# A change to a kernel

A Trainium2 kernel in raw Bass. Each change is traced through the code before it is run; then its result is given, and at the end why.

## The inputs

From the reference program:

~~~python
D_MODEL = 1024
BATCH = 1
SEQ = 256
DEPTH = 1
DEC_BATCH = 8
DEC_SEQ = 1
PAST_LEN = 2048
PAGE_SIZE = 128
HG_HEADS = 8
HG_KEY = 128
HG_VAL = D_MODEL // HG_HEADS
HG_KW = HG_HEADS * HG_KEY
HG_VW = HG_HEADS * HG_VAL
HG_CHUNK = 32
POOL_WINDOWS = (2, 4, 8, 16)
POOL_GROUPS = 4
POOL_W = D_MODEL
POOL_GW = POOL_W // POOL_GROUPS
POOL_BUF = 15
N_EXPERTS = 32
TOP_K = 4
D_FF = D_MODEL
SWIGLU_LIMIT = 7.0
SWIGLU_ALPHA = 1.702
MOE_BLOCK = 128
PLE_DIM = 256
EPS = 1e-6
IN_COLS = 2 * HG_KW + 2 * HG_VW + POOL_W + 2 * D_MODEL
kernel_name = "hgrn2_pool_gated_moe_ple_step"
_drawn_inputs = setup_inputs
def setup_inputs(seed: int = 0) -> dict:
    key = jax.random.key(seed)
    ks = iter(jax.random.split(key, 32))
    def nrm(shape, scale):
        return scale * jax.random.normal(next(ks), shape, jnp.float32)
    def gain(shape):
        return 1.0 + nrm(shape, 0.05)
    return {
        "x_prompt": nrm((BATCH, SEQ, D_MODEL), 1.0),
        "x_sample": nrm((DEC_BATCH, DEC_SEQ, D_MODEL), 1.0),
        "p_prompt": nrm((DEPTH, BATCH, SEQ, PLE_DIM), 1.0),
        "p_sample": nrm((DEPTH, DEC_BATCH, DEC_SEQ, PLE_DIM), 1.0),
        "state_hgrn": nrm((DEPTH, DEC_BATCH, HG_HEADS, HG_KEY, HG_VAL), 0.5),
        "state_pool": nrm((DEPTH, DEC_BATCH, POOL_BUF, POOL_W), 1.0),
        "g_mix": gain((DEPTH, D_MODEL)),
        "w_in": nrm((DEPTH, D_MODEL, IN_COLS), D_MODEL ** -0.5),
        "hg_lb_logits": nrm((DEPTH + 1, HG_KW), 0.1),
        "hg_norm": gain((DEPTH, HG_VAL)),
        "w_pool": nrm((DEPTH, POOL_GROUPS, POOL_GW, POOL_GW), POOL_GW ** -0.5),
        "pool_scale": gain((DEPTH, POOL_W)),
        "w_out": nrm((DEPTH, D_MODEL, D_MODEL), D_MODEL ** -0.5),
        "g_ffn": gain((DEPTH, D_MODEL)),
        "w_router": nrm((DEPTH, D_MODEL, N_EXPERTS), D_MODEL ** -0.5),
        "b_router": nrm((DEPTH, N_EXPERTS), 0.01),
        "w_gate": nrm((DEPTH, N_EXPERTS, D_MODEL, D_FF), D_MODEL ** -0.5),
        "b_gate": nrm((DEPTH, N_EXPERTS, D_FF), 0.01),
        "w_up": nrm((DEPTH, N_EXPERTS, D_MODEL, D_FF), D_MODEL ** -0.5),
        "b_up": nrm((DEPTH, N_EXPERTS, D_FF), 0.01),
        "w_down": nrm((DEPTH, N_EXPERTS, D_FF, D_MODEL), D_FF ** -0.5),
        "b_down": nrm((DEPTH, N_EXPERTS, D_MODEL), 0.01),
        "g_ple": gain((DEPTH, D_MODEL)),
        "w_ple_gate": nrm((DEPTH, D_MODEL, D_MODEL), D_MODEL ** -0.5),
        "w_ple_proj": nrm((DEPTH, PLE_DIM, D_MODEL), PLE_DIM ** -0.5),
        "g_final": gain((D_MODEL,)),
    }
def setup_inputs(seed=0):
    import zlib
    import numpy as np
    out = dict(_drawn_inputs(seed))
    spreads = {}
    factors = {'b_gate': 8.0, 'b_up': 8.0, 'b_down': 8.0, 'g_ple': 7.31}
    for name, (base, spread) in spreads.items():
        noise = np.random.default_rng([zlib.crc32(name.encode()), seed]).standard_normal(out[name].shape)
        drawn = base * np.exp(spread * noise) if base else spread * noise
        out[name] = __import__('jax').numpy.asarray(drawn.astype(out[name].dtype))
    for name, factor in factors.items():
        out[name] = (out[name] * factor).astype(out[name].dtype)
    return out
~~~

## The kernel

This version passes the check below. Parts that the changes do not touch are left out, as marked.

~~~python
from contextlib import ExitStack
import numpy as np
import concourse.bass as bass
from concourse import mybir
F32 = mybir.dt.float32
I32 = mybir.dt.int32
U32 = mybir.dt.uint32
ALU = mybir.AluOpType
ACT = mybir.ActivationFunctionType
AX_X = mybir.AxisListType.X
P = 128
D = 1024
SEQ = 256
NS = 8
T = SEQ + NS
TS = (P, P, NS)
NT = len(TS)
ORD = (2, 0, 1)
KD = D // P
H = 8
CH = 32
NCH = SEQ // CH
WINDOWS = (2, 4, 8, 16)
BUF = 15
NE = 32
TOPK = 4
CAP = 64
NBLK = -(-T // CAP)
NTAB = NBLK * NE + 2
LIMIT = 7.0
ALPHA = 1.702
EPS = 1e-6
FAR = 4096.0
HALF = 512
PLE = 256
GRAN = 2048
NGRAN = 3 * D * D // (P * GRAN)
# ... lines 38 to 43 stand in the diff
            ("u", 4096), ("u", 4608), ("gb", 6144), ("gb", 6656)]
NSLOT = 4
def bank_jobs():
    jobs = []
    def chunk(kind, n, pair, drains):
        for t in range(2):
            jobs.append(((kind, n, t), 2 * pair + t, drains[t]))
    jobs += [(("hT", 0, 0), 0, "a"), (("lb",), 7, "v"), (("hT", 0, 1), 1, "v")]
    jobs += [(("hT", 1, 0), 2, "a"), (("hT", 1, 1), 3, "v"), (("hT", 2, 0), 4, "v")]
    for kind, drain in (("q", "v"), ("f", "a")):
        for h in range(H):
            jobs.append(((kind, h), h % 4, drain))
    jobs.append((("gf",), 5, "v"))
    chunk("v", 0, 0, "av")
    jobs += [(("v", "s", j), 4, "v") for j in range(4)]
    chunk("v", 1, 1, "av")
    jobs.append((("os",), 7, "v"))
    jobs += [(("gT", c), c % 4, "v") for c in range(KD)]
    jobs += [(("gaT", c), c % 4, "a") for c in range(4)]
    for n in range(4):
        jobs.append((("score", n // 2, n % 2), 5 + n % 3, "v"))
    for n in range(4):
        jobs.append((("kT", n // 2, n % 2), 5 + (n + 1) % 3, "a"))
    jobs += [(("gaT", c), c % 4, "a") for c in range(4, KD)]
    for n in range(4):
        jobs += [(("dS", n // 2, n % 2, c), 4 + c, "v") for c in range(4)]
        jobs += [(("uT", c), c % 4, "a") for c in (2 * n, 2 * n + 1)]
    jobs += [(("o", t, half), 4 + 2 * t + half, "v") for t in range(2) for half in range(2)]
    jobs += [(("gbT", c), c % 3, "a") for c in range(4)]
    jobs += [(("ur", half), 6 + half, "a") for half in range(2)]
    jobs += [(("bo",), 3, "v")]
# ... lines 75 to 92 left out
def build(nc, x_prompt, x_sample, p_prompt, p_sample, state_hgrn, state_pool, g_mix, w_in,
# ... lines 94 to 99 left out
    drain_count, before = {}, {}
    seen, last = {"a": 0, "v": 0}, {}
    for name, bank, e in jobs:
        seen[e] += 1
        drain_count[name] = seen[e]
        before[name] = last.get(bank)
        last[bank] = name
    with ExitStack() as ctx:
# ... lines 108 to 110 left out
        bank = [ctx.enter_context(nc.psum_tensor(f"bank{n}", [P, HALF], F32)) for n in range(8)]
        at = [0]
# ... lines 113 to 132 left out
        BAND = take(4 * (144 + P))
# ... lines 134 to 182 left out
        sums = [view(BAND, 544).rearrange("p (k t) -> p k t", k=2),
                view(G0 + KD * (T + 16), 544).rearrange("p (k t) -> p k t", k=2)]
# ... lines 185 to 203 left out
        y_sb = sig_sb = view(G12 + D, D)
        g_sb = actT = view(TMP, D)
        u_sb = act_sb = view(G0, D)
        comb = view(BAND, T)
# ... lines 208 to 218 left out
        small.at = 0
# ... lines 220 to 297 left out
        s_mixed = sem("combined_slice_added_to_turned_x")
# ... lines 299 to 358 left out
        def _(sp):
# ... lines 360 to 377 left out
            def load_experts(i, e, split=False):
                for at_ in range(2 * NGRAN * PER - (2 if split else 0)):
# ... lines 380 to 416 left out
            for at_ in range(19, 2 * NGRAN * PER):
# ... lines 418 to 421 left out
            with sp.Fori(1, PAIRS // PER - 1) as q:
                load_experts(PER * q, 2 * PER * q)
            load_experts(PAIRS - PER, NE - 2 * PER, split=True)
            for j in range(2):
                for one in range(2):
                    at_ = 2 * NGRAN * PER - 2 + one
                    sp.wait_ge(s_used, 2 * NGRAN * (PAIRS - PER) + at_ + 3)
                    done = s_gr[at_ % RING] if j else s_half[one]
                    sp.dma_start(gran[at_ % RING][:, j, :], source(at_, NE - 2 * PER)[:, j, :]).then_inc(done, 16)
# ... lines 431 to 433 left out
            with sp.If(more > 0):
                with sp.Fori(1, NBLK) as b:
                    with sp.Fori(0, PAIRS // PER) as q:
                        load_experts(b * PAIRS + PER * q, 2 * PER * q)
# ... lines 438 to 440 left out
        def _(pool):
# ... lines 442 to 523 left out
            def finish(r1):
# ... lines 525 to 529 left out
                for t, first, n, parts_ in ((0, 12, 1, 2), (2, 14, 3, 1), (1, 16, 4, 3)):
                    s = stat[lanes(t), first:first + 1]
                    pool.wait_ge(s_sqf, 6 * r1 + n)
                    step(pool.tensor_scalar(s, s, EPS, None, ALU.add))
                    for c in range(1, parts_):
                        more_ = stat[lanes(t), first + c:first + c + 1]
# ... lines 536 to 544 left out
        def _(pe):
# ... lines 546 to 703 left out
            for t in range(2):
                for half in range(2):
# ... lines 706 to 708 left out
                    for j in range(4):
                        h = 4 * half + j
                        pe.matmul(job_bank(name)[:, j * P:(j + 1) * P],
                                  score[:, 2 * t + half, j * P:(j + 1) * P], v[:, t, h * P:(h + 1) * P],
                                  start=(j == 0), stop=True, skip_group_check=True)
                    wait_drained(pe, ("dS", t, half, 3))
                    for j in range(4):
                        h = 4 * half + j
                        for c in range(4):
                            n = 4 * t + c
                            if n > 0:
                                ins = pe.matmul(job_bank(name)[CH * c:CH * c + CH, j * P:(j + 1) * P],
                                                qh[:, h, n * CH:(n + 1) * CH], state[n][:, h, :], start=False, stop=True,
                                                skip_group_check=True, tile_position=(0, CH * c))
# ... lines 723 to 796 left out
            def every_other(k):
                first = 2 * P * (k // 2) + k % 2
                return slice(first, first + 2 * P - 1, 2)
# ... lines 800 to 812 left out
            def logits(out, t, ks):
                for k in ks:
                    for c in (0, 32)[:1 if t < 2 else 2]:
                        ins = pe.matmul(out[c:c + TS[t], t * NE:(t + 1) * NE], hT[:, k, toks(t)], wr[:, k, :],
                                        start=(k == 0), stop=(k == KD - 1), skip_group_check=True)
# ... lines 818 to 842 left out
            def rank(t, lhs, rows, s, start, stop):
                return pe.matmul(bank[4][rows, t * NE:(t + 1) * NE], lhs, msk[lanes(s), s, :], start=start, stop=stop,
                                 skip_group_check=True)
            def count(s, start, stop):
                return pe.matmul(bank[4][0:8, 3 * NE:4 * NE], ones[lanes(s), 0:8], msk[lanes(s), s, :], start=start,
                                 stop=stop, skip_group_check=True)
            rank(0, before_t, slice(0, P), 0, True, True)
            rank(1, ones, slice(0, P), 0, False, False)
            rank(2, ones, slice(0, P), 0, False, False)
            for c in (0, 32):
                rank(2, before_t[0:NS, 0:NS], slice(c, c + NS), 2, False, False)
            count(0, False, False)
            count(2, False, False)
            keep_warm(1, bank[5])
            pe.wait_ge(s_rt, 2)
            rank(1, before_t, slice(0, P), 1, False, True)
            rank(2, ones, slice(0, P), 1, False, True)
            fill_done(count(1, False, True), ("rank",))
            keep_warm(2, bank[5])
            def turn_weights():
                pe.wait_ge(s_rt, 4)
                begin(("wT",))
                for t in range(NT):
                    for r in range(4):
                        ins = pe.matmul(bank[5][r * NE:(r + 1) * NE, toks(t)], wdn[lanes(t), t, :],
                                        ident[lanes(t), lanes(t)], start=True, stop=True, tile_position=(0, r * NE))
                fill_done(ins, ("wT",))
            def down_bias(k):
                rows = slice(k // 4 * NE, (k // 4 + 1) * NE)
                pe.matmul(bank[2 + k % 4][:, 0:T], bias_dd[rows, (k % 4) * P:(k % 4 + 1) * P], wT[rows, :], start=True,
                          stop=False, skip_group_check=True, tile_position=(rows.start, 0))
# ... lines 874 to 880 stand in the diff
                    begin(("pT", k))
                    for t in range(NT):
                        ins = pe.transpose(job_bank(("pT", k))[:, toks(t)], ptok[lanes(t), t, k * P:(k + 1) * P],
                                           ident[lanes(t), lanes(t)])
                    fill_done(ins, ("pT", k))
            GATE, UP, AT, XG, Y, CT = bank[0:2], bank[2:4], bank[4:6], bank[6:8], bank[0:2], bank[7]
            def hp(one):
                return slice(CAP * one, CAP * one + CAP)
            def gather(ks, signal=None):
                for k in ks:
                    for t in range(2):
                        ins = pe.matmul(XG[k // 4][:, (k % 4) * P:(k % 4 + 1) * P], h2[:, t, every_other(k)], oh[:, t, :],
                                        start=(k % 4 == 0 and t == 0), stop=False, skip_group_check=True)
                        if signal and k % 4 == 0 and t == 0:
                            ins.then_inc(signal, 1)
            def gather_samples(halves_=range(2)):
                for k in range(4):
                    for c in halves_:
                        rows = slice(32 * c, 32 * c + NS)
                        ins = pe.matmul(XG[c][:, k * P:(k + 1) * P], h2[rows, 2, every_other(4 * c + k)], oh[rows, 2, :],
                                        start=False, stop=True, skip_group_check=True, tile_position=(32 * c, 0))
                        if k == 3:
                            ins.then_inc(s_xg, 1)
            def turn_half(out, src, c, signal=None):
                for j in range(4):
                    k = 4 * c + j
                    ins = pe.transpose(out[c][:, j * P:(j + 1) * P], src[:, every_other(k)], ident)
                    if signal and k == 0:
                        ins.then_inc(signal, 1)
                return ins
            def project(t, n):
                name = ("pp", t, n)
                begin(name)
                for k in range(2):
                    for j in ((n,) if t < 2 else range(4)):
                        ins = pe.matmul(piece(("pp", t, j)), pT[k][:, toks(t)], wproj[:, k, cols(t, j)],
# ... lines 917 to 923 stand in the diff
                        at_ = 2 * NGRAN * n + 8 * m + 2 * g + one
                        if isinstance(i0, int) and i0 == 0 and at_ in early:
                            pe.wait_ge(s_early[at_], 16)
                            yield early[at_]
                        elif isinstance(i0, int) and i0 == 0:
                            place = place_of(at_)
                            pe.wait_ge(s_gr[place], 16 if at_ <= 16 else 16 * ((at_ - 19) // RING + 2))
                            yield gran[place]
                        else:
                            pe.wait_ge(s_gr[at_ % RING], i0 * (16 * 2 * NGRAN // RING) + 16 * ((at_ - 19) // RING + 2))
                            yield gran[at_ % RING]
                def products(m, out, src, first, steps=range(4)):
                    for g in steps:
                        if m == 2 and g % 2 == 0:
                            pe.wait_ge(s_aTs, 2 * i + g // 2 + 1)
                        if opening and m == 0 and g == 2:
                            gather(range(4, KD))
                            gather_samples((1,))
                            keep_warm(2, bank[5])
                        if m == 0 and g == 2:
# ... lines 944 to 950 stand in the diff
                            pe.wait_ge(s_mixed, 8 * (i + 1))
                            project(2, 0)
                        if project_tiles and m == 1:
                            for half in ((), (0,), (1, 2), (3,))[g]:
                                project(half // 2, half % 2)
                        halved = last and (m, g) == (2, 3)
                        if halved:
                            w = [gran[(2 * NGRAN * PER - 2 + one) % RING] for one in range(2)]
                            for one in range(2):
                                pe.wait_ge(s_half[one], 16)
                        else:
                            w = list(granules(m, g))
                        for j in range(2):
                            if halved and j == 1:
                                w = list(granules(m, g))
                            k = 2 * g + j
                            for c in range(2):
                                if halved and j == 1 and c == 1:
                                    ins.then_inc(s_yh, 1)
                                for one in range(2):
                                    ins = pe.matmul(out[c][hp(one), :],
                                                    src[:, k * P + CAP * one:k * P + CAP * one + CAP],
                                                    w[one][:, j, halves(c)], start=(first and k == 0),
                                                    stop=(k == KD - 1))
                                    if m == 1 and k == 0 and c == 0 and one == 0:
                                        ins.then_inc(s_used, 1)
                                    if j == 1 and c == 1 and not (g == 3 and one == 1):
                                        ins.then_inc(s_used, 1)
                    return ins
                def biases(rs, n_esel):
# ... lines 981 to 985 left out
                def next_gate_steps():
                    biases(range(2), i + 2)
                    for g in range(3):
                        if g != 1:
                            pe.wait_ge(s_xe, 2 * i + 3 + g // 2)
                        w = list(granules(0, g, n + 1))
                        for j in range(2):
                            k = 2 * g + j
                            for c in range(2):
                                for one in range(2):
                                    ins = pe.matmul(GATE[c][hp(one), :],
                                                    xT_e[:, k * P + CAP * one:k * P + CAP * one + CAP],
                                                    w[one][:, j, halves(c)], start=False, stop=False)
                                    if j == 1 and c == 1:
                                        ins.then_inc(s_used, 1)
                if opening:
                    for name in (("lg", 0), ("lg", 1), ("xq", 0, 0), ("x1", 1, 0)):
                        wait_drained(pe, name)
                    pe.wait_ge(ld["bias"], 64)
                    biases(range(4), i + 1)
                    pe.wait_ge(s_xe, 1)
                elif alone:
                    pe.wait_ge(s_xe, 2 * i + 1)
                    pe.wait_ge(s_mixed, 8 * (i + 1))
                    biases(range(4), i + 1)
                products(0, GATE, xT_e, False, range(0 if opening or alone else 3, 4)).then_inc(s_gate, 1)
                if not (opening or alone):
                    pe.wait_ge(s_mixed, 8 * (i + 1))
                    biases(range(2, 4), i + 1)
                products(1, UP, xT_e, False).then_inc(s_up, 1)
# ... lines 1016 to 1022 stand in the diff
                    gather_samples((0,))
                pe.wait_ge(s_actr, i + 1)
                pe.wait_ge(s_mixed, 8 * (i + 1))
                if project_tiles:
                    wait_drained(pe, ("pp", 1, 1))
                for c in range(2):
                    turn_half(AT, act_sb, c, s_used if last else None).then_inc(s_aT, 1)
                pe.wait_ge(s_ohw, i + 1)
                for t in range(NT):
                    ins = pe.transpose(CT[:, toks(t)], ohw[lanes(t), t, :], ident[lanes(t), lanes(t)])
                ins.then_inc(s_cT, 1)
                products(2, Y, actT, True).then_inc(s_y, 1)
                pe.wait_ge(s_c, i + 1)
                if not last:
                    gather(range(4, KD), s_used)
                    gather_samples((1,))
# ... lines 1039 to 1049 stand in the diff
                    mix(range(4), (2, 3, 4, 5, 6, 7, 0, 1))
                    pe.wait_ge(s_ys, 2 * i + 2)
                    mix(range(4, KD), (2, 3, 4, 5, 6, 7, 0, 1))
                    finish("")
                else:
                    pe.wait_ge(s_ys, 2 * i + 2)
                    if not alone:
                        next_gate_steps()
# ... lines 1058 to 1064 stand in the diff
                        pe.wait_ge(s_mixed, 8 * (i + 1) + k - 3)
                        mix((k,), (2, 3, 4, 5, 2, 3, 4, 5))
            def finish(r):
                blocks = NBLK if r else 1
                def turn_back(t):
                    pe.wait_ge(s_mixed, 8 * (blocks * PAIRS + 1))
                    for half in range(2):
                        name = ("xr" + r, t, half)
                        begin(name)
                        for j in range(4):
                            ins = pe.transpose(job_bank(name)[lanes(t), j * P:(j + 1) * P], xt[:, 4 * half + j, toks(t)], ident)
                        fill_done(ins, name)
                def gate(t, half):
                    name = ("pg" + r, t, half)
                    begin(name)
                    for k in range(KD):
                        for n in ((half,) if t < 2 else range(4)):
                            ins = pe.matmul(gate_piece(r, t, n), xT[:, k, toks(t)], gran[k // 2][:, k % 2, gate_cols(t, n)],
                                            start=(k == 0), stop=(k == KD - 1))
                            if k == KD - 1:
                                fill_done(ins, ("pg" + r, t, n))
                def first_gate(ks):
                    for k in ks:
                        if k % 2 == 0:
                            pe.wait_ge(s_ple[k // 2], 32 if r else 16)
                        pe.wait_ge(s_xTk, (KD if r else 0) + k + 1)
                        if k == 0:
                            pe.wait_ge(s_mixed, 8 * (NBLK * PAIRS + 1) if r else 8 * PAIRS + 2)
                        for half in range(2):
                            name = ("pg" + r, 0, half)
                            if k == 0:
                                begin(name)
                            ins = pe.matmul(gate_piece(r, 0, half), xT[:, k, toks(0)],
                                            gran[k // 2][:, k % 2, gate_cols(0, half)],
                                            start=(k == 0), stop=(k == KD - 1))
                            if k == KD - 1:
                                fill_done(ins, name)
                first_gate(range(4))
                turn_back(0)
                first_gate(range(4, 6))
                turn_back(2)
                turn_back(1)
                first_gate(range(6, KD))
                gate(2, 0)
                gate(1, 0)
                gate(1, 1)
                gate(1, 2)
            pe.wait_ge(s_oh, 1)
            pe.wait_ge(s_h2s, 1)
            pe.wait_ge(s_h2l, 1)
            for t in range(2):
                wait_drained(pe, ("xq", 1, t))
# ... lines 1117 to 1124 stand in the diff
            pair(PAIRS - PER, 1, last=True)
            more = pe.value_load(flag)
            with pe.If(more > 0):
                pe.wait_ge(s_out, 64)
                pe.wait_ge(s_oh, PAIRS + 1)
                gather(range(KD))
                gather_samples()
                with pe.Fori(1, NBLK) as b:
                    with pe.Fori(0, PAIRS // PER) as q:
                        for n in range(PER):
                            pair(b * PAIRS + PER * q, n, alone=True)
                pe.wait_ge(s_xe, 2 * NBLK * PAIRS + 2)
                finish("2")
        @block.scalar
        def _(act):
            def copy_out(name, dst, src):
                wait_filled(act, name)
                drain_done(act.activation(dst, src, ACT.Copy), name)
            def turned(tag, dst, tiles=range(NT)):
                for t in tiles:
                    for half in range(2 if t < 2 else 1):
                        name = (tag, t, half)
                        if drainer[name] == "a":
                            turned_bank(name, dst, copy_out)
            chain = [0]
            def rms(s, n, done, lane=0):
                act.wait_ge(s_act, chain[0])
                act.activation(s, s, ACT.Sqrt, bias=eps[lane:lane + s.shape[0]], scale=1.0 / n).then_inc(done, 1)
            def sum_squares(src, dst, s):
                chain[0] += 1
# ... lines 1155 to 1269 left out
                            stat[32:32 + NS, 16 + h:17 + h])
            rms(stat[32:32 + NS, 16:24], P, s_osq, 32)
            def pool_gate(blocks):
                for c in blocks:
                    name = ("gbT", c)
                    wait_filled(act, name)
                    drain_done(act.activation(gbT[:, c, :], job_bank(name)[:, 0:T], ACT.Sigmoid), name)
            pool_gate(range(4))
            for half in range(2):
                name = ("ur", half)
                copy_out(name, urows[:, halves(half)], job_bank(name)[0:BUF + NS, :])
            pool_gate(range(4, KD))
            squares(lambda t: h2[:, t, :], 1, (2, 0))
            act.wait_ge(s_rows, 4)
            act.activation(h2[32:32 + NS, 2, :], h2[0:NS, 2, :], ACT.Copy).then_inc(s_h2s, 1)
            squares(lambda t: h2[:, t, :], 1, (1,))
            act.wait_ge(s_rinv, 1)
            act.activation(h2[:, 1, :], x[:, 1, :], ACT.Copy, scale=stat[:, 5:6]).then_inc(s_h2l, 1)
            act.activation(stat[:, 31:32], eps, ACT.Exp)
            act.wait_ge(s_rt, 3)
            act.activation(exw, exw, ACT.Exp).then_inc(s_rta, 1)
            def rows_in(i, c):
                act.wait_ge(s_xg, 2 * i + c + 1)
                for k in range(4 * c, 4 * c + 4):
                    ins = act.activation(xT_e[:, k * P:(k + 1) * P], bank[6 + c][:, (k % 4) * P:(k % 4 + 1) * P], ACT.Copy,
                                         scale=gffn[:, k:k + 1])
                ins.then_inc(s_xe, 1)
            def projected(t, n):
                name = ("pp", t, n)
                copy_out(name, pps[t][lanes(t), cols(t, n)], piece(name))
            def times_gain(pairs, done):
# ... lines 1301 to 1312 stand in the diff
                    for n in range(4):
                        projected(2, n)
                    for t in range(2):
                        for n in range(2):
                            projected(t, n)
                if last:
                    times_gain(PAIRS - 1, s_xTg)
                if not last:
                    rows_in(i + 1, 0)
                act.wait_ge(s_cT, i + 1)
                act.activation(comb, bank[7][:, 0:T], ACT.Copy).then_inc(s_c, 1)
                if last:
                    act.wait_ge(s_yh, 1)
                    act.activation(y_sb[:, halves(0)], bank[0][:, :], ACT.Copy).then_inc(s_yhs, 1)
                else:
                    act.wait_ge(s_y, i + 1)
                    act.activation(y_sb[:, halves(0)], bank[0][:, :], ACT.Copy).then_inc(s_ys, 1)
                    rows_in(i + 1, 1)
            def finish(r):
                first = 3 if r else 0
                def sum_x(t):
                    wait_drained(act, ("xr" + r, t, 1))
                    if t != ORD[1]:
                        act.wait_ge(s_sq3, first + (0, 2, 1)[t])
                    act.activation(sq[lanes(t)], xo[lanes(t), t, :], ACT.Square, scale=1.0 / 32,
                                   accum_out=stat[lanes(t), 8 + t:9 + t]).then_inc(s_sq3, 1)
                def gated(t, n):
                    name, c = ("pg" + r, t, n), (32 * n if t == 2 else 0)
                    wait_filled(act, name)
                    act.wait_ge(s_r3, (4 if r else 0) + (1, 3, 4)[t])
                    drain_done(act.activation(pgs[lanes(t), t, gate_cols(t, n)], gate_piece(r, t, n), ACT.Sigmoid,
                                              scale=stat[c:c + TS[t], 8 + t:9 + t]), name)
                def sum_final(t, n, c):
                    w = gate_cols(t, n) if t < 2 else slice(0, D)
                    nth = 6 * (1 if r else 0) + (0, 3, 2)[t] + n
                    act.wait_ge(s_xfin, nth + 1)
                    if (t, n) == (0, 0):
                        act.wait_ge(s_sq3, first + 3)
                    else:
                        act.wait_ge(s_sqf, nth)
                    act.activation(sq[lanes(t), w], xo[lanes(t), t, w], ACT.Square, scale=1.0 / 32,
                                   accum_out=stat[lanes(t), c:c + 1]).then_inc(s_sqf, 1)
                if r:
                    times_gain(NBLK * PAIRS, s_xTk)
                for t in (0, 2, 1):
                    sum_x(t)
                gated(0, 0)
                gated(0, 1)
                for n in range(4):
                    gated(2, n)
                for n in range(2):
                    sum_final(0, n, 12 + n)
                sum_final(2, 0, 14)
                gated(1, 0)
                sum_final(1, 0, 16)
                gated(1, 1)
                sum_final(1, 1, 17)
                gated(1, 2)
                sum_final(1, 2, 18)
                act.wait_ge(s_fin, 3 * (1 if r else 0) + 3)
                act.wait_ge(s_xog, (1 if r else 0) + 1)
# ... lines 1374 to 1381 stand in the diff
            finish("")
            more = act.value_load(flag)
            with act.If(more > 0):
                act.wait_ge(s_out, 64)
                rows_in(PAIRS, 0)
                rows_in(PAIRS, 1)
                with act.Fori(1, NBLK) as b:
                    with act.Fori(0, PAIRS) as e:
                        pair(b * PAIRS + e)
                finish("2")
        @block.vector
        def _(dve):
            chain = [0]
            def step(ins):
                chain[0] += 1
                ins.then_inc(s_dve, 1)
                dve.wait_ge(s_dve, chain[0])
            def copy_out(name, dst, src):
                wait_filled(dve, name)
                drain_done(dve.tensor_copy(dst, src), name)
            def turned(tag, dst, tiles=range(NT)):
                for t in tiles:
                    for half in range(2 if t < 2 else 1):
                        name = (tag, t, half)
                        if drainer[name] == "v":
                            turned_bank(name, dst, copy_out)
            dve.wait_ge(s_const, 1)
            dve.wait_ge(s_x[2], 16)
            step(dve.tensor_tensor(htok[0:NS, 2, :], x[0:NS, 2, :], x[0:NS, 2, :], ALU.mult))
            dve.tensor_reduce(stat[0:NS, 2:3], htok[0:NS, 2, :], AX_X, ALU.add).then_inc(s_sqs, 1)
# ... lines 1412 to 1673 left out
            choose((1,))
            dve.tensor_tensor(exw, top[:, :, 0:TOPK], top[:, :, 0:1].to_broadcast([P, NT, TOPK]), ALU.subtract)\
               .then_inc(s_rt, 1)
            one_hot = [P, NT, TOPK, NE]
            dve.wait_ge(s_rt, 2)
            dve.memset(slot_tab[:, :, NBLK * NE:NTAB], 0.0)
            wait_filled(dve, ("rank",))
            def slots_of(b):
                return dve.scalar_tensor_tensor(slot_tab[:, :, b * NE:(b + 1) * NE],
                                                bank[4][:, 0:NT * NE].rearrange("p (t e) -> p t e", t=NT),
                                                FAR - CAP * b, msk, ALU.add, ALU.mult)
            step(slots_of(0))
            select_tokens(0)
            dve.wait_ge(s_rta, 1)
            step(dve.tensor_reduce(ssum, exw, AX_X, ALU.add))
            step(dve.reciprocal(rsum, ssum))
            step(dve.tensor_tensor(exw, exw, rsum.to_broadcast([P, NT, TOPK]), ALU.mult))
            step(dve.tensor_tensor(hit, hit, exw.unsqueeze(3).to_broadcast(one_hot), ALU.mult))
            dve.tensor_reduce(wdn, hit.rearrange("p t k e -> p t e k"), AX_X, ALU.add).then_inc(s_rt, 1)
            def first_rows_in(c):
                dve.wait_ge(s_xg, c + 1)
                dve.tensor_tensor(xT_e[:, halves(c)].rearrange("p (k c) -> p k c", k=4),
                                  bank[6 + c][:, :].rearrange("p (k c) -> p k c", k=4),
                                  gffn[:, 4 * c:4 * c + 4].unsqueeze(2).to_broadcast([P, 4, P]), ALU.mult).then_inc(s_xe, 1)
            first_rows_in(0)
            for b in range(1, NBLK):
                slots_of(b)
            step(dve.tensor_reduce(stat[0:8, 16:17], bank[4][0:8, 3 * NE:4 * NE], AX_X, ALU.max))
            drain_done(dve.tensor_scalar(flag, stat[0:1, 16:17], CAP + 0.5, None, ALU.is_gt), ("rank",))
            dve.memset(wt_tab[:, :, NBLK * NE:NTAB], 0.0)
# ... lines 1704 to 1710 stand in the diff
                weigh_tokens(i)
                dve.wait_ge(s_ohw, i + 1)
                if not last:
                    select_tokens(i + 1)
                dve.wait_ge(s_gate, i + 1)
                for c in range(2):
                    ins = dve.tensor_scalar(g_sb[:, halves(c)], bank[c][:, :], LIMIT, None, ALU.min)
                ins.then_inc(s_gclip, 1)
                dve.wait_ge(s_gsig, i + 1)
                dve.tensor_tensor(g_sb, g_sb, sig_sb, ALU.mult).then_inc(s_dloop, 1)
                if first:
                    wait_drained(dve, ("wT",))
                    dve.memset(stat[:, 20:21], 0.0).then_inc(s_mixed, 8)
                    dve.wait_ge(s_esel, 1)
                dve.wait_ge(s_up, i + 1)
                for c in range(2):
                    ins = dve.tensor_scalar(u_sb[:, halves(c)], bank[2 + c][:, :], LIMIT, -LIMIT, ALU.min, ALU.max)
                ins.then_inc(s_uclip, 1)
                if not last:
                    select_experts(i + 1)
                dve.wait_ge(s_dloop, i + 1)
                dve.wait_ge(s_uclip, i + 1)
                dve.scalar_tensor_tensor(act_sb, u_sb, 1.0, g_sb, ALU.add, ALU.mult).then_inc(s_actr, 1)
                for c in range(2):
                    dve.wait_ge(s_aT, 2 * i + c + 1)
                    dve.tensor_copy(actT[:, halves(c)], bank[4 + c][:, :]).then_inc(s_aTs, 1)
                dve.wait_ge(s_y, i + 1)
                dve.tensor_copy(y_sb[:, halves(1)], bank[1][:, :]).then_inc(s_ys, 2 if last else 1)
                if last:
                    for k in range(KD):
# ... lines 1741 to 1747 left out
                else:
                    for k in range(KD):
                        src = bank[2 + k % 4][:, 0:T]
                        dve.wait_ge(s_mix, 8 * i + k + 1)
                        if first:
# ... lines 1753 to 1757 left out
            def finish(r):
# ... lines 1759 to 1761 left out
                        name = ("xr" + r, t, half)
                        wait_filled(dve, name)
                        drain_done(dve.tensor_copy(xo[lanes(t), t, halves(half)], job_bank(name)[lanes(t), :]), name)
                def final(t, w, n):
                    wait_drained(dve, ("pg" + r, t, n))
                    o = pgs[lanes(t), t, w]
                    step(dve.tensor_tensor(o, pps[t][lanes(t), w], o, ALU.mult))
                    dve.tensor_tensor(xo[lanes(t), t, w], xo[lanes(t), t, w], o, ALU.add).then_inc(s_xfin, 1)
                def scale(t, w, c):
                    dve.wait_ge(s_fin, 3 * r1 + (1, 3, 2)[t])
                    b = stat[lanes(t), c:c + 1]
                    dve.scalar_tensor_tensor(yout[lanes(t), t, w], xo[lanes(t), t, w], b, gfin_b[lanes(t), w],
                                             ALU.mult, ALU.mult).then_inc(s_yout, 1)
                for t in (0, 2, 1):
                    rows_of_x(t)
                dve.wait_ge(s_r3, 4 * r1 + 3)
                for c in range(1, 4):
                    ins = dve.tensor_copy(stat[32 * c:32 * c + NS, 10:11], stat[0:NS, 10:11])
                ins.then_inc(s_r3, 1)
                dve.wait_ge(ld["gfin"], 32 if r else 16)
                final(0, halves(0), 0)
                final(0, halves(1), 1)
                final(2, slice(0, D), 3)
                scale(0, slice(0, D), 13)
                scale(2, slice(0, D), 14)
                final(1, halves(0), 0)
                dve.wait_ge(s_xfin, 6 * r1 + 4)
                dve.tensor_tensor(pgs[:, 1, halves(0)], xo[:, 1, halves(0)], gfin_b[:, halves(0)], ALU.mult)\
                   .then_inc(s_xog, 1)
                final(1, gate_cols(1, 1), 1)
# ... lines 1792 to 1799 stand in the diff
            with dve.If(more > 0):
                dve.wait_ge(s_out, 64)
                select_tokens(PAIRS)
                select_experts(PAIRS)
                with dve.Fori(1, NBLK) as b:
                    with dve.Fori(0, PAIRS) as e:
                        pair(b * PAIRS + e)
                finish("2")
_INS = ["x_prompt", "x_sample", "p_prompt", "p_sample", "state_hgrn", "state_pool", "g_mix", "w_in",
        "hg_lb_logits", "hg_norm", "w_pool", "pool_scale", "w_out", "g_ffn", "w_router", "b_router", "w_gate",
        "b_gate", "w_up", "b_up", "w_down", "b_down", "g_ple", "w_ple_gate", "w_ple_proj", "g_final"]
_OUTS = [(1, SEQ, D), (NS, 1, D), (1, 1, H, P, P), (1, 1, BUF, D), (1, NS, H, P, P), (1, NS, BUF, D)]
def kernel(**inputs):
    import concourse.bacc as _bacc
    from concourse.bass_utils import run_bass_kernel_spmd as _run
    nc = _bacc.Bacc("TRN2", target_bir_lowering=False, num_devices=1)
    arrays, args = {}, []
    for name in _INS:
        a = np.ascontiguousarray(inputs[name])
        arrays[f"in_{name}_dram"] = a
        args.append(nc.dram_tensor(f"in_{name}_dram", a.shape, mybir.dt.from_np(a.dtype), kind="ExternalInput").ap())
    for i, shape in enumerate(_OUTS):
        args.append(nc.dram_tensor(f"out_{i}_dram", shape, F32, kind="ExternalOutput").ap())
    build(nc, *args)
    r = _run(nc, [arrays], core_ids=[0])
    return tuple(r.results[0][f"out_{i}_dram"] for i in range(len(_OUTS)))
~~~

## The check

Each version is built for the chip and then run in the instruction-level simulator with its race detector on. The run must end, and the outputs must be finite and agree with the reference within bounds. A version can fail by a data race, a semaphore race, a deadlock, NaN or inf, wrong values, a read of memory that it has not written, or a refusal by the build. The simulator fills memory that was never written with NaN and refuses most reads of bytes that still belong to an earlier tile.

## Change 1, to the kernel above

~~~diff
--- before.py
+++ after.py
@@ -38,6 +38,7 @@
 RING = 16
 PAIRS = NE // 2
 PER = 2
+LATE = 10
 assert PER * 2 * NGRAN % RING == 0 and PAIRS % (2 * PER) == 0
 W_CHUNKS = [("q", 0), ("q", 512), ("f", 1024), ("f", 1536), ("v", 2048), ("v", 2560),
             ("g", 3072), ("g", 3584), ("ga", 5120), ("ga", 5632),
@@ -874,7 +875,7 @@
             def turn_x1(k):
                 for t in range(NT):
                     pe.matmul(bank[2 + k % 4][:, toks(t)], x[lanes(t), t, k * P:(k + 1) * P], ident[lanes(t), lanes(t)],
-                              start=(t == 0), stop=False, skip_group_check=True)
+                              start=False, stop=False, skip_group_check=True)
             def turn_embeddings():
                 pe.wait_ge(ld["ptok"], 32)
                 for k in range(2):
@@ -917,7 +918,7 @@
                                         start=(k == 0), stop=(k == 1))
                         if k == 1:
                             fill_done(ins, ("pp", t, j))
-            def pair(i0, n, opening=False, second=False, last=False, project_tiles=False, alone=False):
+            def pair(i0, n, opening=False, late=False, last=False, project_tiles=False, alone=False):
                 i = i0 + n
                 def granules(m, g, n=n):
                     for one in range(2):
@@ -944,7 +945,7 @@
                             pe.wait_ge(s_xe, 2 * i + 2)
                         if opening and m == 1 and g == 0:
                             turn_weights()
-                        if second and m == 1 and g == 3:
+                        if late and m == 1 and g == 3:
                             turn_embeddings()
                         if project_tiles and m == 1 and g == 0:
                             pe.wait_ge(ld["wproj"], 16)
@@ -1016,7 +1017,7 @@
                 if project_tiles:
                     wait_drained(pe, ("pp", 2, 3))
                 if not last:
-                    if second:
+                    if late:
                         wait_drained(pe, ("pT", 1))
                     pe.wait_ge(s_oh, i + 2)
                     gather(range(4), s_used)
@@ -1039,11 +1040,10 @@
                 def mix(ks, banks):
                     for k in ks:
                         out = bank[banks[k]][:, 0:T]
-                        if opening:
+                        if late:
+                            down_bias(k)
                             turn_x1(k)
-                        if second:
-                            down_bias(k)
-                        pe.matmul(out, y_sb[:, k * P:(k + 1) * P], comb, start=not (opening or second), stop=True,
+                        pe.matmul(out, y_sb[:, k * P:(k + 1) * P], comb, start=not late, stop=True,
                                   skip_group_check=True).then_inc(s_mix, 1)
                 if last:
                     pe.wait_ge(s_yhs, 1)
@@ -1058,7 +1058,7 @@
                     if opening:
                         for name in (("wT",), ("rank",)):
                             wait_drained(pe, name)
-                    if second:
+                    if late:
                         pe.wait_ge(ld["bdown"], 64)
                     mix(range(4), (2, 3, 4, 5))
                     for k in range(4, KD):
@@ -1117,8 +1117,13 @@
             gather(range(4))
             gather_samples((0,))
             pair(0, 0, opening=True)
-            pair(0, 1, second=True)
-            with pe.Fori(1, PAIRS // PER - 1) as q:
+            pair(0, 1)
+            with pe.Fori(1, LATE // PER) as q:
+                for n in range(PER):
+                    pair(PER * q, n)
+            pair(LATE, 0)
+            pair(LATE, 1, late=True)
+            with pe.Fori(LATE // PER + 1, PAIRS // PER - 1) as q:
                 for n in range(PER):
                     pair(PER * q, n)
             pair(PAIRS - PER, 0, project_tiles=True)
@@ -1301,12 +1306,12 @@
                 act.wait_ge(s_mixed, 8 * (pairs + 1))
                 for k in range(KD):
                     act.activation(xT[:, k, :], xt[:, k, :], ACT.Copy, scale=gple[:, k:k + 1]).then_inc(done, 1)
-            def pair(i, first=False, second=False, last=False, project_tiles=False):
+            def pair(i, first=False, late=False, last=False, project_tiles=False):
                 if first:
                     copy_out(("wT",), wT, bank[5][:, 0:T])
                 act.wait_ge(s_gclip, i + 1)
                 act.activation(sig_sb, g_sb, ACT.Sigmoid, scale=ALPHA).then_inc(s_gsig, 1)
-                if second:
+                if late:
                     for k in range(2):
                         copy_out(("pT", k), pT[k], job_bank(("pT", k))[:, 0:T])
                 if project_tiles:
@@ -1374,8 +1379,10 @@
                 act.activation(yout[:, 1, halves(0)], pgs[:, 1, halves(0)], ACT.Copy,
                                scale=stat[:, 18:19]).then_inc(s_yout_a, 1)
             pair(0, first=True)
-            pair(1, second=True)
-            with act.Fori(2, PAIRS - PER) as i:
+            with act.Fori(1, LATE + 1) as i:
+                pair(i)
+            pair(LATE + 1, late=True)
+            with act.Fori(LATE + 2, PAIRS - PER) as i:
                 pair(i)
             pair(PAIRS - PER, project_tiles=True)
             pair(PAIRS - 1, last=True)
@@ -1704,7 +1711,7 @@
             dve.wait_ge(s_rt, 4)
             step(dve.tensor_copy(wt_tab[:, :, 0:NBLK * NE].rearrange("p t (b e) -> p t b e", e=NE),
                                  wdn.unsqueeze(2).to_broadcast([P, NT, NBLK, NE])))
-            def pair(i, first=False, second=False, last=False):
+            def pair(i, first=False, last=False):
                 if first:
                     first_rows_in(1)
                 dve.wait_ge(s_xg, 2 * i + 2)
@@ -1792,8 +1799,7 @@
                 final(1, gate_cols(1, 2), 2)
                 scale(1, halves(1), 18)
             pair(0, first=True)
-            pair(1, second=True)
-            with dve.Fori(2, PAIRS - 1) as i:
+            with dve.Fori(1, PAIRS - 1) as i:
                 pair(i)
             pair(PAIRS - 1, last=True)
             more = dve.value_load(flag)
~~~

### Trace

1. The hunks, in order.
- `LATE = 10`: a new constant. PAIRS = 16, PER = 2.
- `turn_x1`: `start=(t == 0)` becomes `start=False`; banks 2..5, columns `toks(t)`, reads `x`, `ident`.
- PE `pair`: `second` renamed `late`.
- `turn_embeddings()` moves from pair 1 to pair 11; reads `ptok`, writes the `("pT", k)` banks.
- `wait_drained(pe, ("pT", 1))` moves to pair 11.
- `mix`: `down_bias(k)` then `turn_x1(k)`, both in the late pair; `start=not late`; reads `bias_dd`, `wT`, `x`, `y_sb`, `comb`; `s_mix`.
- The `ld["bdown"]` wait moves to pair 11.
- PE loop is split in two around pairs 10 and 11.
- ACT `pair`: the `pT` copies move to pair 11.
- ACT loop is split around pair 11.
- DVE `pair` loses `second`.
- DVE loop starts at 1.

2. Does every engine still run 16 pairs? PE: pairs 0, 1; `Fori(1, 5)` gives q = 1..4, pairs 2..9; `pair(LATE, 0)` and `pair(LATE, 1)` give 10, 11; `Fori(6, 7)` gives 12, 13; then 14, 15. ACT: 0; `Fori(1, 11)` gives 1..10; 11; `Fori(12, 14)` gives 12, 13; 14; 15. DVE: 0; 1..14; 15. Sixteen each, and PE and ACT both mark pair 11 as late.

3. Do the granule waits hold for the integer `i0 = 10`? NGRAN = 3·1024·1024 / (128·2048) = 12. The first two branches need `i0 == 0`, so the `else` runs: `i0 * (16 * 24 // 16) + 16 * ((at_ - 19) // 16 + 2)`. For at_ = 0: 240 + 0 = 240. For at_ = 47: 240 + 48 = 288. The old loop trip q = 5 gave the same values with the same `gran[at_ % RING]`. `next_gate_steps` in pair 11 asks with n + 1 = 2, at_ = 48: 240 + 48 = 288, equal to pair 12's base 12·24 = 288. The counts are unchanged.

4. Are the `s_used`, `s_mix`, `s_mixed` counts altered? `down_bias` and `turn_x1` carry no increment; `.then_inc(s_mix, 1)` stays on the `y_sb` matmul, eight per pair. No count moves.

5. Does accumulation in pair 11 come out right? `down_bias(k)` writes `bank[2 + k % 4][:, 0:T]` with `start=True`, M = 128, all four quadrants, 264 columns. The Trainium skill page "PSUM — Partial Sum Buffer" states that the first matmul clears the bits of the bank over the quadrants written and that any matmul sets the bits on its columns. So columns 0..263 are set. `turn_x1` with `start=False` adds at 0..127, 128..255, 256..263, and the `y_sb` matmul adds last. With banks `(2, 3, 4, 5, 2, 3, 4, 5)`, `out` equals `bank[2 + k % 4]` for k = 0..7. Pairs 0 and 1 now use `start=True` and overwrite. The bias and x each enter the sum exactly once.

6. Do different row tiles write one bank? `down_bias(0)` uses row tile 0 with 32 rows, `down_bias(4)` row tile 32, both into bank 2. Between them stands `pe.wait_ge(s_mixed, 8 * (i + 1) + k - 3)`: for i = 11, k = 4 it is 97, the DVE's drain of slice 0, which follows `s_mix`. That orders the two. New is the neighbour of `down_bias(k)`: `turn_x1(k)` at t = 0 and 1 uses all 128 rows, so it shares rows with the bias tile and is not a different row tile of one tiling mode. At t = 2 the operand `x[lanes(2), 2, ...]` has 8 rows; `lanes` is left out, though `x[0:NS, 2, :]` on the DVE places those rows at partitions 0..7. For k ≥ 4 that is row tile 0 against the bias's row tile 32 in one bank, with two full-row matmuls issued between them into that bank. The same PSUM page says matmuls start and complete in program order, and also warns that different row tiles in one bank need software ordering. The full-row matmul at t = 0 needs rows 32..63 of the array, which the bias matmul holds, so the t = 2 matmul does not run beside it. This is a remaining risk, with no printed conflict.

7. Are banks 2..5 free when `down_bias` writes in pair 11? Banks 2, 3 were read by the clip that raises `s_uclip`; the DVE waits `s_uclip` before raising `s_actr`, and PE waits `s_actr >= 12`. Banks 4, 5 were read by the `actT` copies raising `s_aTs`; PE waits `2 * i + g // 2 + 1` = 23, then 24. Both come before `mix`.

8. Do `x`, `wT` and `bias_dd` survive until pair 11? `x` was last read in pair 0's mix, `wT` and `bias_dd` in pair 1's. Inside pairs the writes go, among others, to `xT_e`, `g_sb`/`actT` (TMP), `u_sb` (G0), `y_sb` (G12 + D), `comb` (BAND) and, in left-out lines, `xt`, `oh`, `ohw`. The placements of `x`, `wT`, `bias_dd`, `xt` and the `gran` ring are left out. Two printed facts narrow it. `x` had to survive all of pair 0, whose granules come from `early` and `place_of`; at_ 19..47 of the first batch also go through `gran[place]`. `wT` and `bias_dd` had to survive most of pair 1. If ring place or `xt` lay over `x`, the later read would be a race. `xt` was written for slice k while `turn_x1` of later slices still read `x` columns, which speaks against a simple overlay. The ring's placement cannot be settled from the printed lines.

9. Is `wT` ordered before its read? ACT copies it in pair 0; PE's `wait_drained(pe, ("wT",))` stays under `opening`. `ld["bdown"] >= 64` is waited in pair 11 before `mix`.

10. Does moving `turn_embeddings` disturb the fill and drain counts? The `("pT", k)` jobs are ACT's. Between pair 0's `("wT",)` and pair 14's `("pp", ...)` no other job is filled or drained in the printed pairs, so the order wT, pT, pp is kept on both engines. At m = 1, g = 3 of pair 11, banks 2, 3 hold UP and 0, 1 GATE. The pT banks are left out of the job list; `wait_drained(pe, ("pT", 1))` before `gather(range(4))` points at banks 6, 7. Those were read by `rows_in(11, ·)`, and PE has waited `s_xe >= 24`. ACT copies pT after its sigmoid of pair 11, which depends only on `s_gate`, raised earlier by PE: no cycle. PE waits for the drain before the gather, and `project` reads `pT` in pair 14.

11. Does `ptok` survive to pair 11, and is `pT`'s space free? Its placement and the point of its load are left out. A later read of `ptok` is the same kind of exposure as step 8. A later write of `pT` shortens its life, which adds no overlap.

12. Did the DVE use `second`? The diff removes the parameter and changes no line of the body, so the body did not name it. `if first:` handles pair 0, which receives slices without x; a copy then later adds remain a sum.

13. Weighing. Counts, start flags, bank reuse and job order close on printed lines. The riskiest new access that can be traced is `down_bias(4)` into bank 2, closed by `pe.wait_ge(s_mixed, 8 * (i + 1) + k - 3)`. The open exposure is the longer life of `x`, `wT`, `bias_dd` and `ptok`, whose placements are left out; an overlay would show as a data race or as wrong values. The printed lines show no fault, so the forecast is a pass, with a race as the likeliest alternative.

Verdict before the run: it passes the check (chance of passing: 66 in 100).

### Result

The version failed with a data race.

~~~text
PsumBankConflict: PSUM bank conflict (core 0): PE WRITE(bank2) and the earlier PE WRITE(bank2) both use PSUM bank 2, partitions 0-31, and nothing orders them: the earlier instruction is PE instruction #2721 and engine PE is only synchronized with PE instructions through #2705. PSUM collision: two Tensor Engine matmuls from different row tiles (stationary operands at SBUF partitions 32 and 0, tiling mode 32x128) write the same PSUM bank quadrant (partitions 0-127 and 0-127) without ordering. The PE array runs different row tiles of one tiling mode concurrently; on trn2 this is NRT error 1004 (PSUM_COLLISION) at 4 or more fp32 columns per matmul and silently wrong sums at 1-2 columns.
Prior Instruction I-3575 :  PE Matmult wait:S[combined_slice_added_to_turned_x]>=97 out=[dt.float32@bank2_set:[[512, 128], [1, 264]]] in=[dt.float32@arena_set+1755435:[[53208, 32], [1, 264]], dt.float32@arena_set+1743488:[[53208, 32], [1, 128]]] start_tensor_calc=True stop_tensor_calc=False tile_size=(32, 128) tile_position=(32, 0) 
Current Instruction I-3578 :  PE Matmult out=[dt.float32@bank2_set+256:[[512, 128], [1, 8]]] in=[dt.float32@arena_set+50560:[[53208, 8], [1, 8]], dt.float32@arena_set+27136:[[53208, 8], [1, 128]]] start_tensor_calc=False stop_tensor_calc=False tile_size=(32, 128) tile_position=(0, 0) 
~~~

## Trying a fix

Step 6 left this open: in bank 2, `down_bias(4)` (row tile 32, after the wait for 97) and `turn_x1(4)` at t = 2 (row tile 0) lack a semaphore between them; full-row matmuls give none. Separate late pairs put the existing `s_mixed` waits between them, for k = 4..7.

~~~diff
--- before.py
+++ after.py
@@ -876,5 +876,5 @@
                 for t in range(NT):
                     pe.matmul(bank[2 + k % 4][:, toks(t)], x[lanes(t), t, k * P:(k + 1) * P], ident[lanes(t), lanes(t)],
-                              start=False, stop=False, skip_group_check=True)
+                              start=(t == 0), stop=False, skip_group_check=True)
             def turn_embeddings():
                 pe.wait_ge(ld["ptok"], 32)
@@ -919,5 +919,5 @@
                         if k == 1:
                             fill_done(ins, ("pp", t, j))
-            def pair(i0, n, opening=False, late=False, last=False, project_tiles=False, alone=False):
+            def pair(i0, n, opening=False, turn=False, late=False, last=False, project_tiles=False, alone=False):
                 i = i0 + n
                 def granules(m, g, n=n):
@@ -1041,8 +1041,9 @@
                     for k in ks:
                         out = bank[banks[k]][:, 0:T]
+                        if turn:
+                            turn_x1(k)
                         if late:
                             down_bias(k)
-                            turn_x1(k)
-                        pe.matmul(out, y_sb[:, k * P:(k + 1) * P], comb, start=not late, stop=True,
+                        pe.matmul(out, y_sb[:, k * P:(k + 1) * P], comb, start=not (turn or late), stop=True,
                                   skip_group_check=True).then_inc(s_mix, 1)
                 if last:
@@ -1122,5 +1123,5 @@
                 for n in range(PER):
                     pair(PER * q, n)
-            pair(LATE, 0)
+            pair(LATE, 0, turn=True)
             pair(LATE, 1, late=True)
             with pe.Fori(LATE // PER + 1, PAIRS // PER - 1) as q:
~~~

Pair 10 adds `x` and pair 11 the bias, each once, in the groupings the opening and second pairs used. `turn_x1` opens its own group again, so its `start=(t == 0)` returns. The `s_mixed` waits stand between the row tiles, and no count moves. The remaining risk is the longer life of `x`, `wT`, `bias_dd` and `ptok`, whose placements are left out; a race there could have been hidden by the first fault. Chance of passing: 82 in 100.

The patched version passed the check.

The pass confirms that two late pairs, with the `s_mixed` wait between them, satisfy the check and that the longer lives of `x`, `wT`, `bias_dd` and `ptok` raise no reported race; the patched version was not run on a chip. The patch cures the fault. It gives up having bias and x in one mix: x now enters in pair 10.

## Why change 1 failed

The Trainium skill page "PSUM — Partial Sum Buffer" leaves to software the ordering of writes by different row tiles into one bank and quadrant; queue order alone is not that ordering. Before the change, pair 0's mix took x and pair 1's mix took the bias, with the waits on DVE's drains between them.

On a chip, 8 columns would collide if the two writes overlapped (not run).

The trace in hindsight. Step 6 found the exact pair, "row tile 0 against the bias's row tile 32 in one bank", then dismissed it: "so the t = 2 matmul does not run beside it". It assumed that a full-row matmul in between orders two row tiles. In-order start and completion does not exclude overlap, and the step had itself noted that software must order such writes. The printed `mix` shows no wait between `down_bias(k)` and `turn_x1(k)`, so "no printed conflict" was false.

Step 13 closed `down_bias(4)` with the wait of 97, but that wait comes before it and orders it only against what came earlier; "The printed lines show no fault" was false too. Its "bank reuse and job order close on printed lines" also went too far: the collision lies in the reuse of bank 2 within one mix, and step 10 had said that the pT banks are left out of the printed job list.

The counts in steps 2, 3, 7 and 10 recount correctly. Step 10's "depends only on `s_gate`" was too narrow: ACT waits `s_gclip`, which the DVE raises after its waits on `s_xg`, `s_ohw` and `s_gate`. Its conclusion of no cycle held, since the patched version keeps the same order. The longer lives raised in steps 8 and 11 remain in the patched version (`x` read in pair 10; `wT`, `bias_dd` and `ptok` in pair 11), and the check reported nothing there.

To carry over. When a change brings two matmuls that each use only part of the array's rows into one PSUM bank and quadrant, work out each one's row tile for every loop index. Where the tiles differ within one tiling mode, look for a semaphore wait between them that follows the first one's completion, or an explicit drain; queue order or full-row matmuls in between do not satisfy the check.
